# A change to a kernel

A Trainium2 kernel in Tile. Each change is traced through the code before it is run; then its result is given, and at the end why.

## The inputs

From the reference program:

~~~python
D_MODEL = 2048
BATCH = 1
SEQ = 256
DEPTH = 2
CHUNK = 64
N_META = 16
Q_BLOCK = 128
N_MIXERS = 2
RMS_EPS = 1e-6
DA_HEADS = 8
DA_HEAD_DIM = D_MODEL // (2 * DA_HEADS)
DA_V_DIM = 2 * DA_HEAD_DIM
ROPE_THETA = 500000.0
ROPE_DIM = DA_HEAD_DIM // 4
POOL_WINDOWS = (2, 4, 8, 16)
POOL_GROUPS = len(POOL_WINDOWS)
POOL_GROUP_DIM = D_MODEL // POOL_GROUPS
N_ATTN_LAYERS = (DEPTH + 1) // 2
N_POOL_LAYERS = DEPTH // 2
DEPTH_2 = 1
PLE_DIM = 256
NORM_EPS = 1e-6
RW_HEADS = 16
RW_HEAD_DIM = 64
RW_WIDTH = RW_HEADS * RW_HEAD_DIM
RW_DECAY_LORA = 64
RW_A_LORA = 64
RW_GATE_LORA = 160
RW_GN_EPS = 64e-5
RW_COLS = 3 * RW_WIDTH + RW_DECAY_LORA + RW_A_LORA + RW_GATE_LORA
RW_SPLITS = (RW_WIDTH, 2 * RW_WIDTH, 3 * RW_WIDTH, 3 * RW_WIDTH + RW_DECAY_LORA, 3 * RW_WIDTH + RW_DECAY_LORA + RW_A_LORA)
MLA_HEADS = 8
MLA_Q_RANK = 512
MLA_KV_RANK = 512
MLA_NOPE = 128
MLA_ROPE = 64
MLA_V = 128
MLA_COLS = MLA_Q_RANK + MLA_KV_RANK + MLA_ROPE
ROPE_BASE = 10000.0
D_FF = 5632
def setup_inputs(seed=0):
    out = dict(first_inputs(seed))
    for name, value in second_inputs(seed + 1).items():
        if name != "x":
            out[name + "_2"] = value
    return out
def setup_inputs(seed=0):
    import zlib
    import numpy as np
    out = dict(_drawn_inputs(seed))
    spreads = {}
    factors = {'pre_mix_norm_2': 2.904,
     'rw_w2_2': 8.0,
     'rw_k_k_2': 7.636,
     'rw_lnx_w_2': 35.959,
     'rw_lnx_b_2': 36.711,
     'mla_q_norm_2': 8.0,
     'mla_kv_norm_2': 8.0,
     'post_mix_norm_2': 5.35,
     'pre_ffn_norm_2': 4.68,
     'conv_b_2': 4.758,
     'post_ffn_norm_2': 22.845,
     'ple_norm_2': 30.396}
    for name, (base, spread) in spreads.items():
        noise = np.random.default_rng([zlib.crc32(name.encode()), seed]).standard_normal(out[name].shape)
        drawn = base * np.exp(spread * noise) if base else spread * noise
        out[name] = __import__('jax').numpy.asarray(drawn.astype(out[name].dtype))
    for name, factor in factors.items():
        out[name] = (out[name] * factor).astype(out[name].dtype)
    return out
~~~

## The kernel

This version passes the check below. Parts that the changes do not touch are left out, as marked.

~~~python
import heapq
import math
from collections import deque
from contextlib import ExitStack
import numpy as np
import concourse.bass as bass
import concourse.tile as tile
from concourse import mybir
from concourse._compat import with_exitstack
F32 = mybir.dt.float32
F32R = mybir.dt.float32r
I32 = mybir.dt.int32
# ... lines 13 to 18 left out
KT = 16
S = 256
# ... lines 21 to 23 left out
FF = 5632
NF = FF // 128
CB = 8
NCHUNK = 6240 // CB
RC = 32
# ... lines 29 to 33 left out
def vector_table():
    t, n = {}, 0
    for name, cnt in [
        ("pre0", 16), ("pre1", 16), ("post0", 16), ("post1", 16), ("lam", 4), ("subln", 2),
        ("pscale", 16), ("premix", 16), ("mu", 27), ("w0", 8), ("a0", 8), ("kk", 8), ("ka", 8),
        ("rk", 8), ("lnw", 8), ("lnb", 8), ("qn", 4), ("kvn", 4), ("postmix", 16),
# ... lines 40 to 61 left out
class Flow:
# ... lines 63 to 70 left out
    def spawn(self, gen, lane=None, delay=0):
        if lane is None:
            self.push(gen, None, self.now + delay)
            return
        q = self.lanes.setdefault(lane, deque())
        q.append(gen)
        if len(q) == 1:
            self.push(gen, lane, self.now + delay)
    def step(self):
        due, _, gen, lane = heapq.heappop(self.heap)
        self.now = max(self.now, due)
        try:
            n = next(gen)
# ... lines 84 to 91 left out
    def tick(self, n):
        to = self.now + n
        while self.heap and self.heap[0][0] <= to:
            self.step()
        self.now = max(self.now, to)
# ... lines 97 to 105 left out
class Weights:
    def __init__(self, nc, dram, raw, hi, lo, ahead, dma_ahead):
        self.nc, self.dram = nc, dram
        self.praw, self.phi, self.plo = raw, hi, lo
# ... lines 110 to 112 left out
        self.raw, self.hi, self.lo = {}, {}, {}
# ... lines 114 to 120 left out
            t = self.praw.tile([128, CB * 128], F32, tag="raw", name=f"raw{i}")
# ... lines 122 to 124 left out
    def split_to(self, n):
        while self.done < min(n, NCHUNK):
# ... lines 127 to 132 left out
            for i in range(self.parts):
                s = rng(i * w, w)
                self.nc.scalar.activation(hi[:, s], raw[:, s], AF.Copy)
# ... lines 136 to 139 left out
    def next(self, spec):
        i = len(self.plan)
        self.plan.append(spec)
        c, b = divmod(i, CB)
        if b == 0:
            self.hi.pop(c - 1, None)
            self.lo.pop(c - 1, None)
            self.split_to(max(c + self.ahead, c + 1))
            self.load_to(min(c + self.dma_ahead, self.done + 3))
            self.ahead = min(self.ahead + 1, self.most)
        s = rng(b * 128, 128)
        return self.hi[c][:, s], self.lo[c][:, s]
class Acc:
    def __init__(self, ps):
        self.ps = ps
        self.free = False
# ... lines 156 to 158 left out
def trunk_kernel(ctx, tc, out, wdram, vecs, consts, h0, pT, positions, upto=None):
    nc = tc.nc
    ctx.enter_context(tc.manual_schedule())
    def pool(name, bufs=1, space=None, stack=ctx):
# ... lines 163 to 167 left out
    praw = pool("praw", 4)
# ... lines 169 to 176 left out
    W = Weights(nc, wdram, praw, phi, plo, 5, 9)
    F = Flow()
# ... lines 179 to 182 left out
    h = hp.tile([128, KT, L1], F32, name="h")
    nc.sync.dma_start(vec[:, 0:64], vecs[:, 0:64])
    for i in range(8):
        nc.sync.dma_start(h[:, rng(2 * i, 2), :], h0[:, rng(2 * i, 2), :])
        W.load_to(min(i + 1, 4))
        if i == 3:
            nc.sync.dma_start(cst, consts[:, :NCS])
    nc.sync.dma_start(vec[:, 64:], vecs[:, 64:NV])
    def C(name, n):
        return cst[:, rng(CST[name], n)]
    def V(name, i=0, n=1):
        return vec[:, rng(VEC[name] + i, n)]
    ident = C("ident", 128)
    ones = C("ones", 128)
    gX = cp.tile([128, 2, 2, S], F32R, name="gX")
    mhalf = cp.tile([128, 4], F32, name="mhalf")
    nc.gpsimd.memset(mhalf, -0.5)
    warm = cp.tile([128, 4], F32, name="warm")
    nc.scalar.activation(warm, mhalf, AF.Exp)
    over = {}
    for n in (D, 512):
        over[n] = cp.tile([128, 1], F32, name=f"over{n}")
        nc.gpsimd.memset(over[n], 1.0 / n)
    X = xp.tile([128, 2, KT, L1], F32R, name="X")
    ring = deque()
    def acc_tile():
        if len(ring) == 3:
            F.until(lambda: ring[0].free)
            ring.popleft()
        a = Acc(accp.tile([128, 512], F32, tag="acc", name="acc"))
        ring.append(a)
        return a
    def bg_tile(lane=0):
        return bgp[lane].tile([128, 512], F32, tag="bg", name="bg")
    def hi_of(hi, src, scale=1.0):
        nc.scalar.activation(hi, src, AF.Copy, scale=scale)
    def lo_of(lo, src, hi, scale=None):
        if scale is None:
            nc.vector.tensor_tensor(lo, src, hi.bitcast(F32), ALU.subtract)
        else:
            nc.vector.scalar_tensor_tensor(lo, src, scale, hi.bitcast(F32), ALU.mult, ALU.subtract)
    def triple(ps, spec, xh, xl, first, last):
        wh, wl = W.next(spec)
        nc.tensor.matmul(ps, lhsT=wh, rhs=xh, start=first, stop=False)
# ... lines 227 to 237 stand in the diff
            accs = [Acc(bg_tile(i // 2)) for i in range(len(tiles))]
        else:
            accs = [acc_tile() if i < 3 else Acc(bg_tile((i - 3) // 2)) for i in range(len(tiles))]
        ks = len(tiles[0][1])
        if lead:
            W.ahead = 2
        for k in range(lead):
            pre(k)
        for k in range(ks):
            if lead and k < ks - 2:
                W.ahead = 2
            if pre and k + lead < ks:
                pre(k + lead)
# ... lines 251 to 260 stand in the diff
            self.acc = sp.tile([128, L1], F32, tag=name, name=name, bufs=1)
            self.tail = None
            self.n = 0
        def add(self, src, last=False):
            T = self.T
            if self.n == 0:
                nc.scalar.activation(self.acc[:, :T], src, AF.Square)
            else:
                t = sp.tile([128, L1], F32, tag="tmp", name="sq", bufs=4)
                nc.scalar.activation(t[:, :T], src, AF.Square)
                if last:
                    self.tail = t
                else:
                    nc.gpsimd.tensor_tensor(self.acc[:, :T], self.acc[:, :T], t[:, :T], ALU.add)
            self.n += 1
    def rstd(box, sq, D_, eps, name, p=sp, waits=(0, 0, 0)):
        T = sq.T
        n = 68 if T == L1 else 128
        nt = T // n
        st = stp.tile([128, 512], F32, tag="st", name="st")
        for i, src in enumerate((sq.acc, sq.tail)):
            for j in range(nt):
                nc.tensor.matmul(st[:n, rng(i * nt + j, 1)], lhsT=src[:, rng(j * n, n)], rhs=over[D_],
                                 start=True, stop=True)
        yield waits[0]
        m = sp.tile([128, 4], F32, tag="rs_m", name="rs_m")
        nc.vector.tensor_copy(m[:n, :nt], st[:n, :nt])
        nc.vector.scalar_tensor_tensor(m[:n, :nt], st[:n, rng(nt, nt)], eps, m[:n, :nt], ALU.add, ALU.add)
        r = sp.tile([128, 4], F32, tag="rs_r", name="rs_r")
        nc.gpsimd.tensor_tensor(r[:n, :nt], m[:n, :nt], mhalf[:n, :nt], ALU.pow)
        yield waits[1]
        bc = stp.tile([128, 512], F32, tag="st", name="st_b")
        for j in range(nt):
            nc.tensor.matmul(bc[:, rng(j * n, n)], lhsT=r[:n, rng(j, 1)].to_broadcast([n, 128]),
                             rhs=ident[:n, :n], start=True, stop=True)
        yield waits[2]
        rb = p.tile([128, T], F32, tag=name, name=name, bufs=1)
        nc.scalar.activation(rb, bc[:, :T], AF.Copy)
        box.ps = bc[:, :T]
# ... lines 300 to 308 left out
    def break_(sq, px, n, dst):
        b = Box()
        g = rstd(b, sq, D, 1e-6, "rb")
        ps = [bg_tile(1), bg_tile(1)]
        def tile(i):
            for k in range(2):
                triple(ps[i // 2][:, rng(i % 2 * S, S)], wspec("w_ple_2", 4 * n + i)(k),
                       px[:, 0, k, :], px[:, 1, k, :], k == 0, k == 1)
        def out(i):
            t = dst(i)
            nc.scalar.activation(t, ps[i], AF.Copy, scale=0.5)
            for u in range(2) if n < 3 else ():
                nc.sync.dma_start(d_e[4 * n + 2 * i + u], t[:, rng(u * S, S)])
        def last():
# ... lines 323 to 325 left out
        next(g)
        tile(1)
        next(g)
        tile(2)
        out(0)
        next(g)
        tile(3)
        for _ in g:
            pass
        F.spawn(last(), delay=30)
        return b
    def wspec(name, m, cols=None):
        c = rng(m * 128, 128) if cols is None else cols
        return lambda k: (name, rng(k * 128, 128), c)
    def into_x(y, rb, hs, T, gain, sq, res=None, keep=None):
        ts = {}
        def product(k):
            if y is not None and k < KT:
                ts[k] = res.tile([128, T], F32, tag="res", name="res", bufs=3)
                eng, r = (nc.gpsimd, rb.v) if k % 2 else (nc.vector, rb.v if k else rb.ps)
                eng.tensor_tensor(ts[k], y[:, k, :], r, ALU.mult)
        def add(k):
            if k >= KT:
                return
            if y is not None:
                nc.vector.tensor_tensor(hs[:, k, :], hs[:, k, :], ts.pop(k), ALU.add)
            hi_of(X[:, 0, k, :T], hs[:, k, :], V(gain, k) if gain else 1.0)
            if sq is not None:
                sq.add(hs[:, k, :], k == KT - 1)
            if keep is not None and k % 2:
                nc.sync.dma_start(keep[:, rng(k - 1, 2), :], hs[:, rng(k - 1, 2), :])
        def rest(k):
            lo_of(X[:, 1, k, :T], hs[:, k, :], X[:, 0, k, :T], V(gain, k) if gain else None)
        state = [0, 0, 0]
        def run(k):
            if state[0] == 0:
                product(0)
                add(0)
                state[:2] = [1, 1]
            for i, (f, ahead) in enumerate(((product, 3), (add, 1), (rest, 0))):
                while state[i] <= min(k + ahead, KT - 1):
                    f(state[i])
                    state[i] += 1
        return run
# ... lines 370 to 378 stand in the diff
                      bg=group > 3)
        y = room()
        for m in range(KT):
            F.spawn(ev(accs[m] if m < group else mtile(wspec(name, m), xs, T), m))
        F.drain()
        return y, sq
    b1 = ExitStack()
    ao_p = pool("ao_p", 1, None, b1)
    AO = ao_p.tile([128, 2, KT, L1], F32R, name="AO")
    at = ExitStack()
    cons = pool("at_c", 1, None, at)
    ap2 = pool("at_2", 2, None, at)
    sq0 = Squares(L1, "sqacc")
    rb0 = Box()
    rtab = cons.tile([128, 2, L1], F32, name="rtab")
    nc.sync.dma_start(rtab, consts[:, NCS:].rearrange("p (i t) -> p i t", i=2))
    rcos = cons.tile([128, L1], F32, name="rcos")
    rsin = cons.tile([128, L1], F32, name="rsin")
    swp = []
    for i in range(2):
        t = cons.tile([128, L1], F32, name=f"swp{i}")
        nc.gpsimd.memset(t, 0.0)
        swp.append(t)
    swn = [0]
    LAM0 = 0.8 - 0.6 * math.exp(-0.3 * 0)
    nlam = cons.tile([128, 1], F32, name="nlam")
    subc = cons.tile([128, 2], F32, name="subc")
    def lam():
        lp = cons.tile([128, 2], F32, name="lp")
        for i in range(2):
            nc.vector.tensor_tensor(lp[:, rng(i, 1)], V("lam", 2 * i), V("lam", 2 * i + 1), ALU.mult)
        yield 20
        lps = stp.tile([128, 512], F32, tag="st", name="lps")
        nc.tensor.matmul(lps[:, :2], lhsT=ones, rhs=lp, start=True, stop=True)
        yield 20
        le = cons.tile([128, 2], F32, name="le")
        nc.scalar.activation(le, lps[:, :2], AF.Exp)
        nc.vector.tensor_tensor(nlam, le[:, 1:2], le[:, 0:1], ALU.subtract)
        nc.vector.tensor_scalar(nlam, nlam, -LAM0, None, ALU.add)
        nc.vector.tensor_scalar(subc, V("subln", 0, 2), 0.5 * (1.0 - LAM0), None, ALU.mult)
# ... lines 419 to 429 left out
    def attn_head(hd, q, k, v, res):
        vn = ap2.tile([128, 3, 256], F32, tag="vn", name="vn", bufs=1)
        for j, (o, n) in enumerate(KTL):
# ... lines 433 to 435 left out
            nc.scalar.activation(vn[:n, j, :], ps[:n, :256], AF.Copy)
# ... lines 437 to 447 left out
        for i in range(2):
# ... lines 449 to 452 left out
            for j in range(3):
                n = QT[j][1]
                nc.vector.tensor_reduce(mx[:n, rng(j, 1)], s[:n, rng(SO[j], QK[j])], AX.X, ALU.max)
# ... lines 456 to 459 left out
            for j in range(3):
                n = QT[j][1]
                nc.scalar.activation(e[:n, rng(SO[j], QK[j])], s[:n, rng(SO[j], QK[j])], AF.Exp,
                                     bias=mx[:n, rng(j, 1)], scale=SCALE1, accum_out=st[:n, j, rng(i, 1)])
# ... lines 464 to 494 left out
        nc.scalar.activation(aT[:72, 0:256], t1[:72, 0:256], AF.Copy)
        nc.scalar.activation(aT[:, 256:384], t1[:, 256:384], AF.Copy)
# ... lines 497 to 510 left out
        on = ap2.tile([128, 3, 256], F32, tag="on", name="on", bufs=1)
# ... lines 512 to 540 left out
    def aspec(kind, hd, i):
        base = {"q": 0, "k": D, "v": 2 * D, "g": 3 * D}[kind] + hd * 256 + i * 128
        return wspec("attn_w_in", 0, base + PERM_INV if kind in "qk" else rng(base, 128))
# ... lines 544 to 546 left out
    def attn_evict(kind, hd, i, a):
# ... lines 548 to 551 left out
        if kind in "qk":
# ... lines 553 to 559 left out
            a.free = True
            nc.gpsimd.tensor_tensor(z[0:48], z[0:48], w[0:48], ALU.add)
            t[tag] = z
        elif kind == "v":
# ... lines 564 to 566 left out
            a.free = True
            if i == 1:
                yield 24
                F.spawn(attn_head(hd, (t["q0"], t["q1"]), (t["k0"], t["k1"]), t["v"], res), 0)
        else:
            z = ap2.tile([128, L1], F32, tag="gz", name="gz", bufs=1)
            nc.vector.tensor_tensor(z, a.ps[:, :L1], rb0.v, ALU.mult)
            a.free = True
            yield 12
            th = ap2.tile([128, L1], F32, tag="gt", name="gt", bufs=1)
            nc.scalar.activation(th, z, AF.Tanh, scale=0.5)
# ... lines 578 to 596 left out
    def after0():
# ... lines 598 to 601 left out
        F.spawn(lam())
    xs0 = xlist(X, L1)
    G = 6
    pre0 = into_x(None, None, h, L1, "pre0", sq0)
    pre0(0)
    W.split_to(1)
    accs = mgroup([(aspec(*o), xs0, L1) for o in order[:G]], pre0, 2, lambda: F.spawn(after0()))
    for o, a in zip(order, accs):
        F.spawn(attn_evict(*o, a))
    for o in order[G:]:
        F.spawn(attn_evict(*o, mtile(aspec(*o), xs0, L1)))
    px = []
    def room0():
# ... lines 615 to 617 left out
        F.spawn(split_embed(px[0], yp.tile([128, 2, S], F32, name="pf0")))
        return yp.tile([128, KT, L1], F32, name="y")
    y, sq = out_proj("attn_w_out", xlist(AO, L1), L1, room0, "post0", lambda k: k in ao_done, 3)
    rp_ = pool("rp0", 1, None, b1)
    rb = break_(sq, px[0], 0, lambda i: rp_.tile([128, 2 * S], F32, name=f"e0{i}"))
    sq1 = Squares(L1, "sqacc2")
    rb1 = Box()
    xsu = xlist(X, L1)
    xsg = xlist(X, S, NM)
    utiles = [(wspec("pool_w_in", i), xsu, L1) for i in range(16)]
    gtiles = [(wspec("pool_w_in", 16 + i), xsg, S) for i in range(16)]
    accs = mgroup(utiles[:4] + gtiles[:1], into_x(y, rb, h, L1, "pre1", sq1, rp_), 3,
                  lambda: F.spawn(rstd(rb1, sq1, D, 1e-6, "rb2", waits=EASY)))
# ... lines 631 to 634 left out
    PO = po_p.tile([128, 2, KT, S], F32R, name="PO")
# ... lines 636 to 638 left out
    nc.vector.tensor_scalar(psc, V("pscale", 0, 16), 0.5, None, ALU.mult)
    po_done = set()
    def evict_u(a, gi, i, mix):
# ... lines 642 to 645 left out
        a.free = True
# ... lines 647 to 660 left out
    def evict_pg(a, i, sgs):
# ... lines 662 to 664 left out
        a.free = True
        yield 12
        th = pp.tile([128, S], F32, tag="pth", name="pth")
        nc.scalar.activation(th, z, AF.Tanh, scale=0.5)
# ... lines 669 to 672 left out
    def evict_po(a, m, sgs):
        yield 5
        while m % 4 not in sgs:
            yield 4
        t = pp.tile([128, S], F32, tag="pgo", name="pgo")
        nc.vector.scalar_tensor_tensor(t, a.ps[:, :S], psc[:, rng(m, 1)], sgs[m % 4], ALU.mult, ALU.mult)
        a.free = True
        hi_of(PO[:, 0, m, :], t)
        yield 16
        lo_of(PO[:, 1, m, :], t, PO[:, 0, m, :])
        po_done.add(m)
    mixes, gates = {}, {}
    def u_tiles(gi):
        mixes[gi] = pp.tile([128, 2, 4, S], F32R, tag="mix", name="mix")
        for i in range(4):
            m = 4 * gi + i
            a = accs[i] if gi == 0 else mtile(*utiles[m])
            F.spawn(evict_u(a, gi, i, mixes[gi]), 2 if gi == 0 else None)
    def g_tiles(gi):
        gates[gi] = {}
        for i in range(4):
            m = 4 * gi + i
            F.spawn(evict_pg(accs[4 + m] if m < 1 else mtile(*gtiles[m]), i, gates[gi]),
                    3 if gi == 0 else None)
    def o_tiles(gi):
        xm = xlist(mixes.pop(gi), S)
        for i in range(4):
            F.spawn(evict_po(mtile(
                lambda k: ("pool_w_group", rng(gi * 512 + k * 128, 128), rng(i * 128, 128)), xm, S),
                4 * gi + i, gates[gi]))
    u_tiles(0)
    g_tiles(0)
    for gi in range(4):
        if gi < 3:
            u_tiles(gi + 1)
        o_tiles(gi)
        if gi < 3:
            g_tiles(gi + 1)
    def room1():
        pl.close()
        yp = pool("y_p1", 1, None, b1)
# ... lines 714 to 720 stand in the diff
    if upto == "b1":
        into_x(y, rb, hx, S, None, None, rp_)(KT)
        nc.sync.dma_start(out, hx)
        b1.close()
        h_ctx.close()
        return W.plan
    d_h = dp.tile([128, KT, S], F32, name="d_h")
    d_g = dp.tile([32, 128, S], F32, name="d_g")
    d_y = dp.tile([2, 8, 128, S], F32, name="d_y")
    d_b = dp.tile([8, 128, S], F32, name="d_b")
    d_m = dp.tile([2, 64, RC * RC], F32, name="d_m")
# ... lines 732 to 737 stand in the diff
        return wspec("w_in_2", 0, cols)
    t2cols = np.concatenate([np.arange(4384, 4416), np.arange(3328, 3360), np.arange(4416, 4448), -np.ones(32, np.int64)])
    accs = mgroup([(win(c), xs2, S) for c in (rng(3072, 128), rng(3200, 128), t2cols, rng(0, 128),
                                              rng(1024, 128))],
                  into_x(y, rb, hx, S, "premix", sq2, rp_, d_h), 3,
                  lambda: F.spawn(rstd(rb2, sq2, D, 1e-6, "rb2", waits=EASY)))
    F.until(lambda: rb2.v is not None)
    rb2 = rb2.v
    b1.close()
    h_ctx.close()
    b2 = ExitStack()
    bp = pool("bp", 1, None, b2)
    omu = bp.tile([128, 27], F32, name="omu")
    nc.vector.tensor_scalar(omu, V("mu", 0, 27), -1.0, 1.0, ALU.mult, ALU.add)
    hw0 = bp.tile([128, 8], F32, name="hw0")
    nc.gpsimd.tensor_scalar(hw0, V("w0", 0, 8), 0.5, None, ALU.mult)
    ha0 = bp.tile([128, 8], F32, name="ha0")
    nc.gpsimd.tensor_scalar(ha0, V("a0", 0, 8), 0.5, None, ALU.mult)
    nka = bp.tile([128, 8], F32, name="nka")
    nc.gpsimd.tensor_scalar(nka, V("ka", 0, 8), -1.0, None, ALU.mult)
    oka = bp.tile([128, 8], F32, name="oka")
    nc.gpsimd.tensor_scalar(oka, V("ka", 0, 8), -1.0, 1.0, ALU.mult, ALU.add)
    waX = bp.tile([128, 2, 1, S], F32R, name="waX")
    cosT = bp.tile([128, S], F32, name="cosT")
    sinT = bp.tile([128, S], F32, name="sinT")
    kA = bp.tile([128, S], F32, name="kA")
    kB = bp.tile([128, S], F32, name="kB")
    bones = C("bones", 128)
    shp = pool("shp", 1, None, b2)
    def rope_tables(zk):
        rp = sl.tile([128, 4, S], F32, tag="yn", name="rp")
        ang, n, r = (rp[:, i, :] for i in range(1, 4))
        pi = rp[:, 0, :].bitcast(I32)
        nc.sync.dma_start(pi, positions.to_broadcast([128, S]))
        yield 30
        nc.vector.tensor_copy(ang, pi)
        nc.vector.tensor_scalar(ang, ang, C("invf", 1), None, ALU.mult)
        MAGIC = 12582912.0
        for dst, off in ((sinT, 0.0), (cosT, 0.25)):
# ... lines 777 to 802 left out
    def shift(a, mi, dst, t, zb=None):
# ... lines 804 to 807 left out
        a.free = True
        yield 10
        x = t["sp"].tile([128, S], F32, tag="zt", name="zt", bufs=2)
        nc.scalar.activation(x, zb[:, 1:], AF.Copy, scale=omu[:, rng(mi, 1)])
        yield 14
        p, q = zb[:, :S], x
        if len(dst.shape) == 3:
            p, q = cs(p), cs(q)
        nc.vector.scalar_tensor_tensor(dst, p, V("mu", mi), q, ALU.mult, ALU.add)
# ... lines 817 to 819 left out
    def open_scan(b):
        for n, shape in (
            ("ar", [128, 4, NCK, 64]), ("gm", [128, 4, NCK, 64]), ("kb", [128, NCK, 4, 64]),
            ("uv", [128, NCK, 4, 64]), ("pc", [128, 4, NCK]),
        ):
            rec[b][n] = sl.tile(shape, F32, tag=n, name=f"{n}{b}")
# ... lines 826 to 842 left out
    def prelim(p, b, r, k, vt, ca, ta, box):
# ... lines 844 to 847 left out
        def tmp(n, shape=None, bufs=2):
            return sp_.tile(shape or [128, S], F32, tag=n, name=n, bufs=bufs)
        cb, pb = t["cb"], t["pb"][p % 2]
        nc.vector.tensor_scalar(ca[:, :, 16:], ca[:, :, 16:], 1.0, None, ALU.add)
        sq = tmp("sq", bufs=1)
        nc.scalar.activation(sq, k, AF.Square, scale=V("kk", p))
        kk0, b0, k2, rka = (tmp(n) for n in ("kk0", "b0", "k2", "rka"))
        nc.vector.tensor_scalar(kk0, k, V("kk", p), None, ALU.mult)
# ... lines 856 to 858 left out
        nc.vector.tensor_scalar(rkb, bones, V("rk", p), None, ALU.mult)
# ... lines 860 to 869 left out
        ps = bg_tile(1)
        nc.tensor.matmul(ps[:, 0:S], lhsT=rkb, rhs=rka, start=True, stop=True)
        nc.tensor.matmul(ps[0:2, rng(S, S)], lhsT=bones[:, 0:128:64], rhs=sq, start=True, stop=True)
        yield 12
        nc.scalar.activation(pb[:, :, 1:], x[:, :, 16:], AF.Exp, scale=-0.5 * DECAY)
        pinv = cs(tmp("rka"))
        nc.scalar.activation(pinv, x[:, :, 16:], AF.Exp, scale=0.5 * DECAY)
        ss = tmp("sq", bufs=1)[0:2]
        nc.scalar.activation(ss, ps[0:2, rng(S, S)], AF.Copy)
# ... lines 879 to 887 left out
    def gram(p, b, r, vt, box):
# ... lines 889 to 903 left out
        ps = bg_tile()
# ... lines 905 to 922 left out
        for half in range(2):
# ... lines 924 to 929 left out
            nc.scalar.activation(t["kb"][0:64, cc, q, :], pv[0:64, :, 0:64], AF.Copy)
            nc.vector.tensor_copy(t["kb"][64:128, cc, q, :], pv[0:64, :, 64:128])
            nc.scalar.activation(t["uv"][0:32, cc, q, :], pv[64:96, :, 0:64], AF.Copy)
            nc.vector.tensor_copy(t["uv"][64:96, cc, q, :], pv[64:96, :, 64:128])
            yield 8
    def solve(b):
# ... lines 936 to 939 left out
        HR = RC // 2
        m = sl.tile([128, RC, RC], F32, tag="yn", name="m")
        s = sl.tile([128, RC], F32, tag="ssv", name="ssv")
        T = sl.tile([128, HR, RC], F32, tag="tts", name="tts")
        nc.gpsimd.memset(T, 0.0)
# ... lines 945 to 952 left out
        Tf = T.rearrange("p r i -> p (r i)")
# ... lines 954 to 956 left out
        for j in range(RC - 1):
# ... lines 958 to 960 left out
            nc.vector.tensor_tensor(
                xv, m[:, j : j + 1, j + 1 :].to_broadcast([128, n, w]),
                T[:, 0:n, j : j + 1].to_broadcast([128, n, w]), ALU.mult)
            nc.vector.tensor_tensor(T[:, 0:n, j + 1 :], T[:, 0:n, j + 1 :], xv, ALU.add)
# ... lines 965 to 967 left out
        for h in range(2):
            nc.sync.dma_start(d_t[b].rearrange("m (r h i) -> h m r i", h=2, i=RC)[h], T[rng(h * 64, 64)])
# ... lines 970 to 977 left out
    def chain(b):
# ... lines 979 to 984 left out
        for c in range(NCK):
# ... lines 986 to 1009 left out
            nc.scalar.activation(uv[32:64, c], us[32:64], AF.Copy)
# ... lines 1011 to 1021 left out
                St = sl.tile([128, 4, 64], F32, tag="S", name="S", bufs=2)
# ... lines 1023 to 1032 left out
    def post(b, lane):
# ... lines 1034 to 1040 left out
        nc.vector.tensor_reduce(mean, yn, AX.X, ALU.add)
# ... lines 1042 to 1048 left out
        nc.vector.tensor_reduce(var, sqt, AX.X, ALU.add)
# ... lines 1050 to 1055 left out
        for q in range(4):
# ... lines 1057 to 1065 left out
            nc.vector.tensor_scalar(yo, ps[:, :S], V("lnw", p), V("lnb", p), ALU.mult, ALU.add)
# ... lines 1067 to 1073 left out
    def pair_in(p, b, begun=()):
# ... lines 1075 to 1082 left out
        def ev_tanh(a, dst, view, bias):
            yield 5
            nc.scalar.activation(dst, view(a.ps[:, :S]), AF.Tanh, bias=bias, scale=0.5)
            a.free = True
# ... lines 1087 to 1096 left out
        def tile(i, mi, dst):
            a = begun[i] if i < len(begun) else mtile(win(rng(i * 1024 + p * 128, 128)), xs2, S)
            F.spawn(ev(a, mi + p, dst), delay=28 if i < len(begun) and i else 0)
        def lora(name, rows, dst, *args):
            fill_until(lambda: rec["wa"])
            a = mtile(lambda k: (name, rows, rng(p * 128, 128)), xlist(waX, S), S)
            F.spawn(ev_tanh(a, dst, *args))
# ... lines 1104 to 1118 left out
        F.spawn(prelim(p, b, r, k, vt, ca, ta_, box), 5)
        F.spawn(run(), 0)
    def gate(i):
        def ev(a):
# ... lines 1123 to 1125 left out
            a.free = True
            yield 12
            nc.scalar.activation(z, z, AF.Tanh, scale=0.5)
            yield 16
            nc.sync.dma_start(d_g[i], z)
        F.spawn(ev(mtile(win(rng(4448 + i * 128, 128)), xs2, S)))
# ... lines 1132 to 1138 left out
    W.parts, W.share = 2, 4
# ... lines 1140 to 1143 left out
    def first_tiles(i, a):
# ... lines 1145 to 1150 left out
        if i == 0:
            nc.scalar.activation(z[0:64], z[0:64], AF.Tanh)
# ... lines 1153 to 1157 left out
        else:
            nc.scalar.activation(z, z, AF.Tanh, scale=0.5)
# ... lines 1160 to 1167 left out
    for i in range(3):
        F.spawn(first_tiles(i, accs[i]))
    for p in range(4):
        pair_in(p, 0, accs[3:5] if p == 0 else ())
    def scan(b):
# ... lines 1173 to 1175 left out
        F.spawn(post(b, 1 - b), 5 if b == 0 else 0)
    F.spawn(scan(0), 0)
# ... lines 1178 to 1181 left out
    F.spawn(scan(1), 0)
    if upto == "scan":
# ... lines 1184 to 1187 left out
        return W.plan
# ... lines 1189 to 1193 left out
    def ev_c(a, t, i, gn, sq, j):
# ... lines 1195 to 1197 left out
        a.free = True
        yield 12
        hi_of(t[:, 0, i, :], z, V(gn, i))
        sq.add(z, i == 3)
        yield 16
        lo_of(t[:, 1, i, :], z, t[:, 0, i, :], V(gn, i))
        if i == 3:
            yield 10
            for _ in rstd(rbl[j], sq, 512, 1e-6, f"rbl{j}", ml, EASY):
                yield _
    for j, (c0, gn) in enumerate(((3360, "qn"), (3872, "kvn"))):
        t = ml.tile([128, 2, 4, S], F32R, name=f"cX{j}")
        cX.append(t)
        sq = Squares(S, ("sqacc", "sqacc2")[j])
        for i in range(4):
            F.spawn(ev_c(mtile(win(rng(c0 + i * 128, 128)), xs2, S), t, i, gn, sq, j))
    xq, xkv = xlist(cX[0], S), xlist(cX[1], S)
    SCALE2 = 192 ** -0.5
    begun = {-1}
    def mla_heads(j, q, pe, k, v):
        two = range(2)
        part = ((0, 0, 128), (128, 128, 256))
        ps = [bg_tile(1) for i in two]
# ... lines 1221 to 1229 left out
        for i in two:
            nc.vector.memset(ps[i][0:64, rng(64, 64)], NEG)
            nc.vector.memset(ps[i][0:64, rng(128 + 192, 64)], NEG)
            for u, (o, _, n) in enumerate(part):
                nc.vector.tensor_reduce(st[:, i, rng(u, 1)], ps[i][:, rng(o, n)], AX.X, ALU.max)
        nc.vector.tensor_scalar(st[:, :, 0:2], st[:, :, 0:2], -SCALE2, None, ALU.mult)
        yield 16
        for i in two:
            for u, (o, _, n) in enumerate(part):
                nc.scalar.activation(e[:, i, rng(o, n)], ps[i][:, rng(o, n)], AF.Exp, bias=st[:, i, rng(u, 1)],
                                     scale=SCALE2, accum_out=st[:, i, rng(2 + u, 1)])
# ... lines 1241 to 1253 left out
        nc.scalar.activation(vn, pv, AF.Copy)
# ... lines 1255 to 1261 left out
        nc.scalar.activation(pT[:, 0, :], pt[0][:, :384], AF.Copy)
# ... lines 1263 to 1278 left out
    def mla_pair(j):
        def ev(a, box, tag, rb):
# ... lines 1281 to 1285 left out
            a.free = True
            box.v = t
        def ev_pe(a, box):
# ... lines 1289 to 1294 left out
            a.free = True
# ... lines 1296 to 1301 left out
        def start(bs):
# ... lines 1303 to 1306 left out
            F.spawn(mla_heads(j, v[1::3], v[0], v[2::3], v[3::3]), 1)
# ... lines 1308 to 1312 left out
        F.spawn(ev_pe(mtile(wspec("mla_w_q_up_2", 0, pcols), xq, S), bs[0]))
        for i, hd in enumerate(hds):
            for n, (name, c0, rb) in enumerate((("mla_w_q_up_2", hd * 192, rbl[0]), ("mla_w_kv_up_2", hd * 256, rbl[1]),
                                                ("mla_w_kv_up_2", hd * 256 + 128, rbl[1]))):
                F.spawn(ev(mtile(wspec(name, 0, rng(c0, 128)), (xq, xkv, xkv)[n], S), bs[1 + 3 * i + n],
                           f"m{'qkv'[n]}{i}", rb))
        F.spawn(start(bs))
# ... lines 1320 to 1324 left out
    W.parts, W.share = 1, 0
# ... lines 1326 to 1328 left out
    h = pool("hp2").tile([128, KT, S], F32, name="h2")
    br_ctx = ExitStack()
    br = pool("br", 1, None, br_ctx)
    yF = []
    for i in range(2):
        t = br.tile([128, 8, S], F32, tag=f"yF{i}", name=f"yF{i}")
# ... lines 1335 to 1338 left out
    def load_gate(i):
        t = br.tile([128, S], F32, tag="gt", name="gt", bufs=8)
        nc.gpsimd.dma_start(t, d_g[i])
        gts[i] = t
    for i in range(8):
        load_gate(i)
    def ev_gate(a, i):
        yield 5
        z = br.tile([128, S], F32, tag=f"lg{i}", name="lg")
        nc.vector.tensor_tensor(z, a.ps[:, :S], rb2, ALU.mult)
        a.free = True
        yield 14
        nc.scalar.activation(z, z, AF.Tanh, scale=0.5)
        gts[i] = z
    for i in gates:
        F.spawn(ev_gate(mtile(win(rng(4448 + i * 128, 128)), xs2, S), i))
    yX = [br.tile([128, 2, 8, S], F32R, tag=f"yX{i}", name=f"yX{i}") for i in range(2)]
    mA = br.tile([128, KT, S], F32, name="mA")
    xg = xlist(gX, S)
    GB = np.concatenate([-np.ones(32, np.int64), np.arange(128, 160), -np.ones(64, np.int64)])
    y_done = set()
    def ev_yg(a, p):
        yield 5
        t = br.tile([128, S], F32, tag="yg", name="yg", bufs=4)
        nc.vector.tensor_tensor(t, a.ps[:, :S], yF[0][:, p, :], ALU.mult)
        a.free = True
        hi_of(yX[0][:, 0, p, :], t)
        yield 14
        lo_of(yX[0][:, 1, p, :], t, yX[0][:, 0, p, :])
        y_done.add(p)
    for p in range(8):
        cc = rng(p * 128, 128)
        F.spawn(ev_yg(mtile(lambda k: ("rw_g2_2", rng(0, 128) if k == 0 else GB, cc), xg, S), p))
    def split_mla():
        for p in range(8):
            hi_of(yX[1][:, 0, p, :], yF[1][:, p, :])
            yield 16
            lo_of(yX[1][:, 1, p, :], yF[1][:, p, :], yX[1][:, 0, p, :])
    F.spawn(split_mla(), delay=30)
    for i in range(4):
        nc.gpsimd.dma_start(h[:, rng(4 * i, 4), :], d_h[:, rng(4 * i, 4), :])
# ... lines 1380 to 1393 stand in the diff
        nc.gpsimd.tensor_tensor(t, t, mA[:, m, :], ALU.add)
        yield 12
        hi_of(X[:, 0, m, :S], t, 0.5)
        yield 16
# ... lines 1398 to 1404 stand in the diff
        for m in range(KT):
            a = accs[m] if j == 0 and m < 4 else mtile(wspec(name, m), xb, S)
            F.spawn(ev_br(a, j, m, gts.pop(j * KT + m)))
    def room2():
# ... lines 1409 to 1415 stand in the diff
        into_x(y, rb, h, S, None, None, rp_)(KT)
        nc.sync.dma_start(out, h)
        br_ctx.close()
        return W.plan
    sq3 = Squares(S, "sqacc2")
# ... lines 1421 to 1427 stand in the diff
    F.until(lambda: rb3.v is not None)
    rb3 = rb3.v
    br_ctx.close()
    ff = ExitStack()
    fy = pool("fy", 1, None, ff)
    y = fy.tile([128, KT, S], F32, name="y3")
    f2 = ExitStack()
    fp = pool("fp", 1, None, f2)
    HF = NF // 2
    fX = fp.tile([128, 2, HF, S], F32R, name="fX")
    px.append(fy.tile([128, 2, 2, S], F32R, name="px3"))
    F.spawn(split_embed(px[3], fp.tile([128, 2, S], F32, name="pf3")), delay=40)
    xbs = []
    for i in range(4):
        xb = fp.tile([128, S + 2], F32, name=f"xb{i}")
        nc.gpsimd.memset(xb[:, 0:2], 0.0)
        xbs.append(xb)
    SG = math.sqrt(2.0 / math.pi)
    gated, fdone = {}, set()
    cvec = fp.tile([128, 4 * 88], F32, name="cvec")
    nc.sync.dma_start(cvec, vecs[:, NV:])
    def ev_up(a, j, half):
# ... lines 1450 to 1458 stand in the diff
        nc.vector.scalar_tensor_tensor(t, xb[:, 1 : S + 1], cvec[:, rng(88 + m, 1)], t, ALU.mult, ALU.add)
        nc.vector.scalar_tensor_tensor(t, xb[:, 0:S], cvec[:, rng(m, 1)], t, ALU.mult, ALU.add)
        yield 4
        if half == 0:
            u = fp.tile([128, S], F32, tag="fu", name="fu", bufs=3)
            nc.scalar.activation(u, t, AF.Square)
            yield 12
            nc.vector.tensor_scalar(u, u, 0.044715 * SG, SG, ALU.mult, ALU.add)
            yield 3
            nc.gpsimd.tensor_tensor(u, u, t, ALU.mult)
            yield 12
            nc.scalar.activation(u, u, AF.Tanh)
            yield 12
            nc.vector.scalar_tensor_tensor(u, u, 1.0, t, ALU.add, ALU.mult)
            yield 4
            gated[j] = u
            return
        while j not in gated:
            yield 3
        nc.gpsimd.tensor_tensor(t, t, gated.pop(j), ALU.mult)
        yield 10
        jj = j % HF
        hi_of(fX[:, 0, jj, :], t, 0.5)
# ... lines 1482 to 1499 stand in the diff
        nc.scalar.activation(y[:, m, :], y[:, m, :], AF.Copy, scale=V("postffn", m))
    for half in range(2):
        for j in range(half * HF, (half + 1) * HF):
            for v in range(2):
                i = 2 * j + v
                if i < G:
                    F.spawn(ev_up(accs[i], j, v), delay=14 * i)
                else:
                    F.spawn(ev_up(mtile(*ups[i]), j, v))
        def dspec(m):
            return lambda k: ("w_down_2", rng((half * HF + k) * 128, 128), rng(m * 128, 128))
        accs2 = mgroup([(dspec(m), xf, S) for m in range(4)], lambda k: F.until(lambda: half * HF + k in fdone),
                       bg=True)
        for m in range(KT):
            F.spawn(ev_down(accs2[m] if m < 4 else mtile(dspec(m), xf, S), m, half))
    F.drain()
    f2.close()
    ep = pool("ep", 1, None, ff)
    ep2 = pool("ep2", 1, None, ff)
    e = ep.tile([128, KT, S], F32, name="e")
    rb = break_(sq, px[3], 3, lambda i: e[:, rng(12 + 2 * i, 2), :].rearrange("p m t -> p (m t)"))
    for m in range(0, 12, 4):
        nc.sync.dma_start(e[:, rng(m, 4), :], d_e[rng(m, 4)].rearrange("m p t -> p m t"))
    y4 = ep.tile([128, KT, S], F32, name="y4")
    sq = Squares(S, "sqacc")
    def ev_p(a, m):
        last = m == KT - 1
# ... lines 1527 to 1543 stand in the diff
        pass
    rb = b.v.rearrange("p (o t) -> p o t", o=1)
    for i in range(8):
        k = rng(2 * i, 2)
        eng = nc.gpsimd if i in (2, 5) else nc.vector
        eng.tensor_tensor(y4[:, k, :], y4[:, k, :], rb.to_broadcast([128, 2, S]), ALU.mult)
        eng.tensor_tensor(h[:, k, :], h[:, k, :], y4[:, k, :], ALU.add)
        nc.sync.dma_start(out[:, k, :], h[:, k, :])
    ff.close()
    return W.plan
PERM_INV = np.empty(128, np.int64)
PERM_INV[0:16] = np.arange(16)
PERM_INV[32:48] = np.arange(16, 32)
PERM_INV[16:32] = np.arange(32, 48)
PERM_INV[48:128] = np.arange(48, 128)
def constants():
    c = np.zeros((128, NC_), np.float32)
    def put(name, a):
        c[: a.shape[0], CST[name] : CST[name] + a.shape[1]] = a
    put("ident", np.eye(128, dtype=np.float32))
    put("ones", np.ones((128, 128), np.float32))
    pos = np.arange(L1, dtype=np.float32)
    inv = np.float32(500000.0) ** (-np.arange(0, 32, 2, dtype=np.float32) / np.float32(32))
    ang = pos[None, :] * inv[:, None].astype(np.float32)
    cos, sin = np.cos(ang).astype(np.float32), np.sin(ang).astype(np.float32)
    cc = np.ones((128, L1), np.float32)
    cc[0:16] = cos
    cc[32:48] = cos
    put("cos", cc)
    ss = np.zeros((64, L1), np.float32)
    ss[0:16] = sin
    ss[32:48] = -sin
    put("sin", ss)
    j = np.arange(128)[:, None] % 32
    i = np.arange(64)[None, :] % 32
    strict = np.arange(64)[None, :] < 32
    put("gmask", np.where(strict, j < i, j <= i).astype(np.float32))
    b = np.zeros((128, 128), np.float32)
    b[:64, :64] = 1
# ... lines 1583 to 1588 left out
def pack_weights(plan, w, out):
    flat = out.reshape(NCHUNK, 128, CB, 128)
    for i, (name, rows, cols) in enumerate(plan):
# ... lines 1592 to 1595 left out
        elif isinstance(cols, np.ndarray):
            flat[c, :, b, cols >= 0] = a[rows][:, cols[cols >= 0]].T
        else:
            flat[c, :, b, :] = a[rows, cols]
def columns(v):
    return np.ascontiguousarray(v.reshape(-1, 128).T)
def pack_vectors(x):
    v = np.zeros((128, NVA), np.float32)
    def put(name, a, i=0):
        v[: a.shape[0], VEC[name] + i : VEC[name] + i + a.shape[1]] = a
# ... lines 1606 to 1618 left out
    for n, k in (("w0", "rw_w0_2"), ("a0", "rw_a0_2"), ("kk", "rw_k_k_2"), ("ka", "rw_k_a_2"),
                 ("rk", "rw_r_k_2"), ("lnw", "rw_lnx_w_2"), ("lnb", "rw_lnx_b_2"),
                 ("qn", "mla_q_norm_2"), ("kvn", "mla_kv_norm_2"), ("postmix", "post_mix_norm_2"),
# ... lines 1622 to 1627 left out
def host_inputs(x):
    tok = np.concatenate([x["meta_tokens"], x["x"][0]], axis=0)
    pt = x["p_2"][0, 0]
    return {
        "vecs": pack_vectors(x),
        "consts": constants(),
        "h0": np.ascontiguousarray(tok.reshape(L1, KT, 128).transpose(2, 1, 0)),
# ... lines 1635 to 1637 left out
def kernel(**inputs):
# ... lines 1639 to 1645 left out
    aps = {
        n: nc.dram_tensor(n, a.shape, mybir.dt.from_np(a.dtype), kind="ExternalInput").ap()
        for n, a in arrays.items()
    }
    out = nc.dram_tensor("out", (128, KT, S), F32, kind="ExternalOutput").ap()
    with _tile.TileContext(nc) as tc:
        plan = trunk_kernel(tc, out, aps["w"], aps["vecs"], aps["consts"], aps["h0"], aps["pT"], aps["pos"])
    mats = {k: v.reshape(-1, v.shape[-1]) for k, v in x.items() if v.ndim > 2}
# ... lines 1654 to 1657 left out
~~~

## The check

Each version is built for the chip and then run in the instruction-level simulator with its race detector on. The run must end, and the outputs must be finite and agree with the reference within bounds. A version can fail by a data race, a semaphore race, a deadlock, NaN or inf, wrong values, a read of memory that it has not written, or a refusal by the build. The simulator fills memory that was never written with NaN and refuses most reads of bytes that still belong to an earlier tile. Tile gives a tile its slot at its first write; tiles of one tag take their slots in the order in which the code first writes them, while other ready work may be reordered; a deadlock over slots is found when the kernel is built.

## Change 1, to the kernel above

~~~diff
--- before.py
+++ after.py
@@ -227,11 +227,26 @@
         nc.tensor.matmul(ps, lhsT=wh, rhs=xl, start=False, stop=False)
         nc.tensor.matmul(ps, lhsT=wl, rhs=xh, start=False, stop=last)
         F.tick(3)
+    def double(ps, spec, pair, xh, first, last):
+        wh, wl = W.next(spec)
+        ps2 = ps.rearrange("p (i t) -> p i t", i=2)
+        if first:
+            nc.tensor.matmul(ps2, lhsT=wh, rhs=pair, start=True, stop=False)
+            nc.tensor.matmul(ps2[:, 0, :], lhsT=wl, rhs=xh, start=False, stop=False)
+        else:
+            nc.tensor.matmul(ps2[:, 0, :], lhsT=wl, rhs=xh, start=False, stop=False)
+            nc.tensor.matmul(ps2, lhsT=wh, rhs=pair, start=False, stop=last)
+        F.tick(3)
+    def product(a, spec, x, n, first, last):
+        if len(x) == 3:
+            double(a.ps, spec, x[2], x[0], first, last)
+        else:
+            triple(a.ps[:, :n], spec, x[0], x[1], first, last)
     def mtile(spec, xs, n):
         a = acc_tile()
         ks = len(xs)
         for k in range(ks):
-            triple(a.ps[:, :n], spec(k), xs[k][0], xs[k][1], k == 0, k == ks - 1)
+            product(a, spec(k), xs[k], n, k == 0, k == ks - 1)
         return a
     def mgroup(tiles, pre=None, lead=0, then=None, bg=False):
         if bg:
@@ -251,10 +266,17 @@
                 if then and k + lead == ks - 1:
                     then()
             for a, (spec, xs, n) in zip(accs, tiles):
-                triple(a.ps[:, :n], spec(k), xs[k][0], xs[k][1], k == 0, k == ks - 1)
+                product(a, spec(k), xs[k], n, k == 0, k == ks - 1)
         return accs
     def xlist(t, n, o=0):
         return [(t[:, 0, k, rng(o, n)], t[:, 1, k, rng(o, n)]) for k in range(t.shape[2])]
+    def xpair(t):
+        return [(t[:, 0, k, :S], t[:, 1, k, :S], t[:, :, k, :S]) for k in range(t.shape[2])]
+    def lower(t, a):
+        nc.scalar.activation(t, a.ps[:, S:], AF.Copy)
+    def whole(t, a):
+        nc.vector.tensor_tensor(t, t, a.ps[:, :S], ALU.add)
+        a.free = True
     class Squares:
         def __init__(self, T, name):
             self.T = T
@@ -370,9 +392,18 @@
     def out_proj(name, xs, T, room, gain, ready, group):
         sq = Squares(T, "sqacc")
         def ev(a, m):
-            if m < KT - 1:
+            last = m == KT - 1
+            if not last:
                 yield 5
-            sq.add(a.ps[:, :T], m == KT - 1)
+            if T == S:
+                lower(y[:, m, :], a)
+                yield 0 if last else 7
+                whole(y[:, m, :], a)
+                yield 0 if last else 7
+                sq.add(y[:, m, :], last)
+                nc.scalar.activation(y[:, m, :], y[:, m, :], AF.Copy, scale=V(gain, m))
+                return
+            sq.add(a.ps[:, :T], last)
             nc.scalar.activation(y[:, m, :], a.ps[:, :T], AF.Copy, scale=V(gain, m))
             a.free = True
         accs = mgroup([(wspec(name, m), xs, T) for m in range(group)], lambda k: F.until(lambda: ready(k)),
@@ -714,7 +745,7 @@
         px.append(yp.tile([128, 2, 2, S], F32R, name="px1"))
         F.spawn(split_embed(px[1], yp.tile([128, 2, S], F32, name="pf1")))
         return yp.tile([128, KT, S], F32, name="y1")
-    y, sq = out_proj("pool_w_out", xlist(PO, S), S, room1, "post1", lambda k: k in po_done, 4)
+    y, sq = out_proj("pool_w_out", xpair(PO), S, room1, "post1", lambda k: k in po_done, 4)
     rp_ = pool("rp1", 1, None, b1)
     rb = break_(sq, px[1], 1, lambda i: rp_.tile([128, 2 * S], F32, name=f"e1{i}"))
     hx = h[:, :, NM:]
@@ -732,6 +763,7 @@
     d_t = dp.tile([2, 64, RC * RC], F32, name="d_t")
     d_s = dp.tile([2, 64, RC], F32, name="d_s")
     xs2 = xlist(X, S)
+    xw2 = xpair(X)
     sq2 = Squares(S, "sqacc2")
     rb2 = Box()
     def win(cols):
@@ -1380,14 +1412,15 @@
     mixed = set()
     def ev_br(a, j, m, g):
         yield 5
+        t = br.tile([128, S], F32, tag="yg", name="mt", bufs=4) if j else mA[:, m, :]
+        lower(t, a)
+        yield 7
+        whole(t, a)
+        yield 2
+        nc.vector.scalar_tensor_tensor(t, g, 1.0, t, ALU.add, ALU.mult)
         if j == 0:
-            nc.vector.scalar_tensor_tensor(mA[:, m, :], g, 1.0, a.ps[:, :S], ALU.add, ALU.mult)
-            a.free = True
             load_gate(m + 8)
             return
-        t = br.tile([128, S], F32, tag="yg", name="mt", bufs=4)
-        nc.vector.scalar_tensor_tensor(t, g, 1.0, a.ps[:, :S], ALU.add, ALU.mult)
-        a.free = True
         if KT + m + 8 < 32 - len(gates):
             load_gate(KT + m + 8)
         yield 18
@@ -1398,7 +1431,7 @@
         lo_of(X[:, 1, m, :S], t, X[:, 0, m, :S], 0.5)
         mixed.add(m)
     for j, name in enumerate(("w_branch_rw_2", "w_branch_mla_2")):
-        xb = xlist(yX[j], S)
+        xb = xpair(yX[j])
         if j == 0:
             accs = mgroup([(wspec(name, m), xb, S) for m in range(4)], lambda k: F.until(lambda: k in y_done),
                           bg=True)
@@ -1409,7 +1442,7 @@
         px.append(br.tile([128, 2, 2, S], F32R, tag="yF0", name="px2"))
         F.spawn(split_embed(px[2], br.tile([128, 2, S], F32, tag="yF1", name="pf2")))
         return mA
-    y, sq = out_proj("w_out_2", xs2, S, room2, "postmix", lambda k: k in mixed, 4)
+    y, sq = out_proj("w_out_2", xw2, S, room2, "postmix", lambda k: k in mixed, 4)
     rp_ = pool("rp2", 1, None, br_ctx)
     rb = break_(sq, px[2], 2, lambda i: br.tile([128, 2 * S], F32, tag=f"e2{i}", name="e2"))
     if upto == "mix":
@@ -1421,7 +1454,7 @@
     rb3 = Box()
     def up_spec(j, half):
         return wspec("w_up_2", half * NF + j)
-    ups = [(up_spec(j, v), xs2, S) for j in range(NF) for v in range(2)]
+    ups = [(up_spec(j, v), xw2, S) for j in range(NF) for v in range(2)]
     G = 5
     accs = mgroup(ups[:G], into_x(y, rb, h, S, "preffn", sq3, rp_), 3,
                   lambda: F.spawn(rstd(rb3, sq3, D, 1e-6, "rb2", waits=EASY)))
@@ -1450,9 +1483,12 @@
         m = half * NF + j
         yield 5
         xb = xbs[(2 * j + half) % 4]
-        nc.vector.tensor_tensor(xb[:, 2:], a.ps[:, :S], rb3, ALU.mult)
-        a.free = True
+        lower(xb[:, 2:], a)
+        yield 7
+        whole(xb[:, 2:], a)
         yield 5
+        nc.gpsimd.tensor_tensor(xb[:, 2:], xb[:, 2:], rb3, ALU.mult)
+        yield 12
         t = fp.tile([128, S], F32, tag=f"ft{half}", name=f"ft{half}", bufs=3)
         nc.scalar.activation(t, xb[:, 2:], AF.Identity, bias=cvec[:, rng(264 + m, 1)], scale=cvec[:, rng(176 + m, 1)])
         yield 12
@@ -1482,18 +1518,19 @@
         yield 10
         lo_of(fX[:, 1, jj, :], t, fX[:, 0, jj, :], 0.5)
         fdone.add(j)
-    xf = xlist(fX, S)
+    xf = xpair(fX)
     sq = Squares(S, "sqacc")
     def ev_down(a, m, half):
         if half == 0:
             yield 5
-            nc.scalar.activation(y[:, m, :], a.ps[:, :S], AF.Copy)
-            a.free = True
+            lower(y[:, m, :], a)
+            yield 7
+            whole(y[:, m, :], a)
             return
         if m < KT - 1:
             yield 5
-        nc.vector.tensor_tensor(y[:, m, :], y[:, m, :], a.ps[:, :S], ALU.add)
-        a.free = True
+        nc.vector.tensor_tensor(y[:, m, :], y[:, m, :], a.ps[:, S:], ALU.add)
+        whole(y[:, m, :], a)
         if m < KT - 1:
             yield 4
         sq.add(y[:, m, :], m == KT - 1)
@@ -1527,17 +1564,20 @@
         if not last:
             yield 5
         t = ep.tile([128, S], F32, tag="et", name="et", bufs=2)
-        nc.scalar.activation(t, a.ps[:, :S], AF.Tanh, scale=0.5)
-        a.free = True
+        lower(t, a)
+        yield 0 if last else 7
+        whole(t, a)
+        yield 0 if last else 7
+        nc.scalar.activation(t, t, AF.Tanh, scale=0.5)
         yield 0 if last else 10
         nc.vector.scalar_tensor_tensor(y4[:, m, :], t, 1.0, e[:, m, :], ALU.add, ALU.mult)
         yield 0 if last else 4
         sq.add(y4[:, m, :], last)
         nc.scalar.activation(y4[:, m, :], y4[:, m, :], AF.Copy, scale=V("plen", m))
-    accs = mgroup([(wspec("w_ple_gate_2", m), xs2, S) for m in range(5)],
+    accs = mgroup([(wspec("w_ple_gate_2", m), xw2, S) for m in range(5)],
                   into_x(y, rb, h, S, None, None, ep2), 3)
     for m in range(KT):
-        F.spawn(ev_p(accs[m] if m < 5 else mtile(wspec("w_ple_gate_2", m), xs2, S), m))
+        F.spawn(ev_p(accs[m] if m < 5 else mtile(wspec("w_ple_gate_2", m), xw2, S), m))
     F.drain()
     b = Box()
     for _ in rstd(b, sq, D, 1e-6, "rb"):
~~~

### Trace

1. The diff, hunk by hunk.
   - `double`, `product`: one `[128,512]` accumulator bank is used as two 256-column halves. `mtile` and `mgroup` now call `product`.
   - `xpair` adds a three-entry operand. `lower` is an ACT read of `a.ps[:, S:]`; `whole` is a DVE add of `a.ps[:, :S]` that sets `a.free`.
   - `out_proj`: a new eviction path when `T == S`, through `y[:, m, :]`.
   - Pool output, `xw2`: operands become pairs over `PO` and `X`.
   - `ev_br`: `t` (tag `yg`, 4 slots) or `mA[:, m, :]`; operand `xpair(yX[j])`.
   - `w_out_2`, `ups`: pairs over `X`.
   - `ev_up`: lower, whole, then a gpsimd multiply by `rb3` in `xb`.
   - `ev_down`: both halves of the bank go into `y`.
   - `ev_p`: `t` (tag `et`, 2 slots) gets lower, whole, tanh.

2. Is the arithmetic of `double` right? With k=0, `wh` times `[xh|xl]` fills columns 0..511 with `start=True`, then `wl*xh` adds into columns 0..255. With k=7 of 16, `wl*xh` goes to half 0, then the pair to both. With k=15 the pair comes last with `stop=last`, covering all 512 columns. Half 0 plus half 1 is the former triple. The moving operand is 2*256 = 512 columns and the output is 512*4 = 2048 bytes, one bank, which the Trainium skill's PSUM page gives as the limit of one matmul. The first matmul clears the bank's bits and sets them on every column, so the later adds accumulate. No pair list has length 1 (16, 8, 22), so `first` and `last` never coincide.

3. Does any eviction read half 1 of a bank filled by `triple`? `lower` appears in `out_proj` under `T == S`, whose two callers pass `xpair(PO)` and `xw2`. It also appears in `ev_br` (pair `xb`), `ev_up` (`xw2`), `ev_down` (`xf`) and `ev_p` (`xw2`). The attention call has T = L1 = 272 and keeps the old path. `win` tiles stay on `xs2` and read only `:S`. Closed.

4. Are both operand parts written before the pair is read? `run(k)` executes `rest` through k, and `mgroup` calls `pre(k + lead)` before product k. `po_done`, `y_done`, `mixed` and `fdone` are each added to after `lo_of`. `split_mla` starts at 30 and issues one column per 16 ticks, about 160 in all, while the j=0 branch runs for hundreds. Closed.

5. `product` inside `into_x` is local to it, so `mgroup` still reaches the outer one.

6. Does `out_proj` keep the order of `sq.add`? Tile 14 is spawned and finishes 19 ticks later, while `mtile` for 15 spends 48 ticks. The last add is last. For `w_out_2`, `y` is `mA`; `room()` runs after every k is in `mixed`, and each add from `mA` precedes that. The Square of `y` is issued before its in-place scaling. Closed.

7. `ev_br`, tag `yg`: for j=1, `t` lives from 5 to about 60 ticks after spawn (7+2+18+12+16). Spawns are 8*3 = 24 ticks apart, so tile m+4 first writes at 101. Four slots suffice. For j=0 the four early tiles use `mA`, no slot. `load_gate(m+8)` is issued after the gate read, and gate 8 is loaded at about 14 while it is popped at about 120.

8. `ev_up` with four `xb` buffers: tile 0 writes at 5 and last reads at 41 (5+7+5+12+12). Tile 4, delayed by 56, writes the same buffer at 61. Tile 1 last reads at 55; tile 5 is spawned at about 60 and writes at 65. Tag `ft0`: first writes at 29, 57, 85 and about 137, with the first tile's last read at 84. Three slots hold. The gpsimd multiply touches only SBUF (`xb`, `rb3`), legal for that engine.

9. `ev_down`: half 0 lowers then adds; half 1 adds columns 256..511 and then 0..255 on DVE. `y` was filled in half 0. The sum is complete and `a.free` follows the last read.

10. `ev_p`, tag `et`, `bufs=2`. The first five accumulators come from one `mgroup`. The loop spawns `ev_p(accs[m], m)` for m = 0..4 with neither lane nor delay, unlike `ev_up` with `delay=14 * i`. `mtile` for m=5 then calls `acc_tile`, which needs `ring[0].free`, now set only at tick 12. So at tick 5 all five generators issue `lower(t, a)`: ACT gets lower0, lower1, lower2, lower3, lower4. At 12 DVE gets whole0..whole4. At 19 ACT gets tanh0..tanh4. At 29 DVE gets the products into `y4`.

11. Can two slots carry that order? lower0 takes slot 0 and lower1 slot 1. lower2 is the first write of the third `et` tile, so it needs the release of `t0`. That release requires the last access of `t0`, the `scalar_tensor_tensor` at tick 29. That product reads `t0` after tanh0, and tanh0 is on ACT behind lower2, lower3 and lower4. The Trainium skill states that the ScalarE queue is strict FIFO. The cycle is lower2 → product0 → tanh0 → lower2.

12. Did the old text have the same pressure without the cycle? There tanh was the first write. ACT issued tanh0..tanh4, and tanh2 waited for product0 on DVE, which needed only tanh0, ahead of it on ACT. Only one ACT access existed per `et` tile, so no chain returned to ACT behind the waiting first write. The new one has two, with three other first writes between them.

13. Could reordering break the cycle? If tanh0 were taken ahead of lower2 on ACT while lower2 lacks its slot, and product0 ahead of whole2 on DVE, the chain would drain. The kernel enters `tc.manual_schedule()`, and its tick counts and staggered delays exist to set the issue order, which points to written order per engine. This context's exact behaviour is not printed, so it is the remaining doubt.

14. Forecast: the split accumulation, the operand writers and the buffers of the other evictions hold. The one fault is `et`: five first writes on ACT with two slots, each slot's release lying behind those writes on the same queue. With the written order kept, this is a slot deadlock found at build, before any value is computed.

Verdict before the run: it deadlocks (chance of passing: 17 in 100).

### Result

The version deadlocked.

~~~text
DeadlockException: Deadlock detected!
Tile raw763_27199 (needed by I-27200, InstDMACopy from kernel.py::122) is waiting for a slot of tag 'raw' of pool 'praw' (bufs=4); all of that tag's slots are held by raw759_27114, raw760_27137, raw761_27159, raw762_27197.
Tile et_27181 (needed by I-27182, InstActivation from kernel.py::276) is waiting for a slot of tag 'et' (without tag= or offset=, a tile's tag is its name) of pool 'ep' (bufs=2); all of that tag's slots are held by et_27177, et_27179.
If the tiles on a line above must be live at the same time, raise bufs= for their tag or give some of them another tag.
  line 1691, in kernel: with _tile.TileContext(nc) as tc:
~~~

## Trying a fix

Steps 10 and 11 found this. The refused `et_27181`, first written by activation I-27182 in `lower`, is the third `et` tile; `et_27177` and `et_27179` hold both slots. `raw763_27199` waits as well, likely because its splits queue behind. One repair is scratch without slots: `y4[:, m, :]`.

~~~diff
--- before.py
+++ after.py
@@ -1564,5 +1564,5 @@
         if not last:
             yield 5
-        t = ep.tile([128, S], F32, tag="et", name="et", bufs=2)
+        t = y4[:, m, :]
         lower(t, a)
         yield 0 if last else 7
~~~

Each `ev_p` works in its own row block of `y4`, so no first write on ACT waits for a later product. The product becomes in place, like the one in `ev_br`, and the Square and the scaling already follow it. The pool needs two tiles fewer. Remaining risk: later slot waits, values or races that the build deadlock hid, since no earlier run reached the simulator. Chance of passing: 87 in 100.

The patched version passed the check.

The run confirms that working in `y4[:, m, :]` removes the slot wait and that the check finds no later failure; the patched version was not run on a chip. It cures the fault for the check, adds no order, and keeps all of change 1. The `raw` reading rests on left-out lines and was not tested alone. "no earlier run reached the simulator" holds for change 1 only: the kernel before it passed the check.

## Why change 1 failed

The rule is that a slot's release must not depend on an instruction queued, on the same in-order engine, behind the first write that waits for the slot. It comes from the message, the code's `tc.manual_schedule()` order and the strict FIFO of the ScalarE queue, which the Trainium skill's PSUM page states. Before change 1, Tanh was the only ScalarE access of an `et` tile, so the product that released a slot needed only a Tanh already ahead in the queue.

On a chip. The build stops while the instructions are being ordered, so no program exists and nothing reaches a chip.

The trace in hindsight. Steps 10 and 11 decided it. Step 12 names the right difference but miscounts: between lower0 and tanh0 stand four other first writes, lower1 to lower4, of which the last three find no free slot. Step 13's doubt, whether a reordering would free the Tanh, is settled by the message: it did not. The patched version passed, which agrees with what the trace held of the other evictions in step 14.

To carry over. When an eviction's single access on one in-order engine becomes a first write plus a later access on that engine, count at every first write the instances, its own included, that have begun and whose second access is queued after it. Where `tc.manual_schedule()` fixes that engine's order, more of them than the tag's `bufs` is a deadlock.
